# A change to a kernel

A Trainium2 kernel in raw Bass. Each change is traced through the code before it is run; then its result is given, and at the end why.

## The inputs

From the reference program:

~~~python
D_MODEL = 1024
BATCH = 1
SEQ = 1024
DEPTH = 1
MEM_LEN = 256
MIX_WIDTH = D_MODEL
GDN_HEADS = 4
GDN_HEAD_DIM = 128
GDN_WIDTH = GDN_HEADS * GDN_HEAD_DIM
CFM_WIDTH = MIX_WIDTH - GDN_WIDTH
GDN_SHORT_CONV = 4
CHUNK = 64
CFM_KERNEL = 31
XATTN_HEADS = 4
XATTN_HEAD_DIM = D_MODEL // XATTN_HEADS
D_FF = 2816
FFN_CONV = 3
EPS = 1e-6
IN_COLS = 4 * GDN_WIDTH + 2 * GDN_HEADS + 2 * CFM_WIDTH
HG_HEADS = 8
HG_DK = 128
HG_DV = D_MODEL // HG_HEADS
HG_CHUNK = 64
RET_HEADS = 8
RET_DV = D_MODEL // RET_HEADS
RET_DK = RET_DV // 2
RET_CHUNK = 128
ROPE_BASE = 10000.0
HG_Q = HG_HEADS * HG_DK
HG_V = HG_HEADS * HG_DV
RET_Q = RET_HEADS * RET_DK
RET_V = RET_HEADS * RET_DV
SPLITS = [HG_Q, HG_Q, HG_V, HG_V, RET_Q, RET_Q, RET_V, RET_V, D_MODEL, D_MODEL]
D_IN = sum(SPLITS)
_drawn_inputs = setup_inputs
def setup_inputs(seed=0):
    out = dict(first_inputs(seed))
    for name, value in second_inputs(seed + 1).items():
        if name != "x":
            out[name + "_2"] = value
    return out
def setup_inputs(seed=0):
    import zlib
    import numpy as np
    out = dict(_drawn_inputs(seed))
    spreads = {}
    factors = {'cfm_ln_b': 4.79,
     'ffn_conv_b': 4.028,
     'norm_g_2': 7.528,
     'b_ada_2': 7.663,
     'hg_lb_logits_2': 8.0,
     'hg_norm_g_2': 8.0,
     'ret_norm_g_2': 8.0}
    for name, (base, spread) in spreads.items():
        noise = np.random.default_rng([zlib.crc32(name.encode()), seed]).standard_normal(out[name].shape)
        drawn = base * np.exp(spread * noise) if base else spread * noise
        out[name] = __import__('jax').numpy.asarray(drawn.astype(out[name].dtype))
    for name, factor in factors.items():
        out[name] = (out[name] * factor).astype(out[name].dtype)
    return out
~~~

## The kernel

This version passes the check below. Parts that the changes do not touch are left out, as marked.

~~~python
from contextlib import ExitStack
import numpy as np
import concourse.bass as bass
from concourse import mybir
F32 = mybir.dt.float32
F32R = mybir.dt.float32r
I32 = mybir.dt.int32
ACT = mybir.ActivationFunctionType
ALU = mybir.AluOpType
AX_X = mybir.AxisListType.X
P = 128
D = 1024
T = 1024
NT = T // P
NK = D // P
MEM = 256
NM = MEM // P
STRIP = 2048
SC = STRIP // NK
HALF = STRIP // 2
WC = 2 * SC
EPS = 1e-6
GH, GD = 4, 128
# ... lines 24 to 29 left out
FF = 2816
FT = FF // P
FTAPS = 3
FG = FT // 2
LEVELS = 7
HH = 8
RDK = 64
N_K, N_V = D // SC, D // SC
N_CFM = 2 * CW // SC
N_GATE = GW // WC
N_QKV = 3 * GW // SC
# ... lines 41 to 47 stand in the diff
ADA_PARTS = NK // 2
N_HT = 2 * D // SC
N_HI = D // WC
# ... lines 51 to 53 left out
MEM_STRIPS = [("k", j) for j in range(N_K)] + [("v", j) for j in range(N_V)]
DURING_DELTA, _a = [], 0
for _r, _n in enumerate(ADA_JOBS[1:]):
# ... lines 57 to 69 stand in the diff
    FIRST_STRIP[_name] = len(HALVES)
    if _name in RINGS:
        _ring, _since = RINGS[_name], len(SLOT)
# ... lines 73 to 81 stand in the diff
NSTRIPS, NHALVES = len(HALVES), sum(HALVES)
SPLIT_STRIPS = [j for j in range(NSTRIPS) if PART_AT[j] is not None]
Z_HI, Z_RQ, Z_RK, Z_RV, Z_HZ, Z_GA, Z_GB, Z_RZ = 0, 1024, 1536, 2048, 3072, 4096, 5120, 6144
ZW = 7168
class Steps:
    def __init__(self, sem, names, ahead=1, base=0):
        self.sem, self.names, self.n, self.ahead = sem, names.split(), len(names.split()), ahead
        self.next, self.base = 0, base
    def start(self, eng):
        eng.sem_inc(self.sem, self.ahead * self.n)
    def at(self, name, rnd):
        return (rnd + self.ahead) * self.n + (self.names.index(name) + 1 + self.base)
    def done(self, ins, *names):
        for name in names:
            assert self.names[self.next] == name, (self.names[self.next], name)
            self.next = (self.next + 1) % self.n
        ins.then_inc(self.sem, len(names))
def after(eng, steps, name, rnd, back=0):
    eng.wait_ge(steps.sem, steps.at(name, rnd) - back * steps.n)
def prior(eng, steps, name, rnd):
    if rnd >= 0:
        after(eng, steps, name, rnd)
def build(nc, d, out):
    ctx = ExitStack()
    with ctx:
        base = (nc.sbuf_base + 63) // 64 * 64
        top = {"at": base}
        def place(name, shape, dt=F32, at=None):
            at = top if at is None else at
            size = int(np.prod(shape[1:])) * 4
            t = nc.alloc_sbuf_tensor_at(name, shape, dt, offset=at["at"])
            at["at"] += (size + 63) // 64 * 64
            return t
        def sem(name):
            return ctx.enter_context(nc.semaphore(name))
# ... lines 117 to 133 left out
        w_raw = place("w_raw", [P, STRIP])
        w_hi = [place(f"w_hi{s}", [P, HALF], F32R) for s in range(4)]
        w_lo = [place(f"w_lo{s}", [P, HALF], F32R) for s in range(4)]
        act_hi_at = top["at"]
        act_hi = place("act_hi", [P, NK, T], F32R)
        act_lo = place("act_lo", [P, NK, T], F32R)
        ab_at = top["at"]
        ab = place("ab", [P, NT, 2 * GH])
# ... lines 142 to 153 left out
        pp = [ctx.enter_context(nc.psum_tensor(f"pp{i}", [P, 1024], F32)) for i in range(4)]
        def bank(b):
            return pp[b // 2][:, (b % 2) * 512:(b % 2) * 512 + 512]
# ... lines 157 to 164 left out
        w_loaded = [sem(f"w_loaded{h}") for h in range(2)]
        w_split, w_ready, w_used = sem("w_split"), sem("w_ready"), sem("w_used")
# ... lines 167 to 177 left out
        def mixed(x, l, pair=None):
            sz, whole = 1 << l, x[:, :, :]
# ... lines 180 to 185 left out
        def weights_ready(pe, j):
            pe.wait_ge(w_ready, halves_ready(j, HALVES[j]))
        def columns(w, j, k, c, n):
            per = 2 * NK // HALVES[j] // 2
            at = k % per * (HALF // per) + c
            return w[SLOT[PART_AT[j] + k // per]][:, at:at + n]
        freed = [0, 0]
# ... lines 193 to 200 stand in the diff
            ins.then_inc(w_used, 1)
        def product_T(pe, j, mt, dst, n=T, frees=True, acts=None, cols=P):
            hn = min(n, 512)
            high, low = acts or (act_hi, act_lo)
            for k in range(NK):
                for w, both in ((w_hi, (high, low)), (w_lo, (high,))):
                    for a in both:
                        for h in range(n // hn):
# ... lines 209 to 213 left out
                            if frees:
                                begin(last)
                                frees = False
            return last
        def product_rows(pe, j, t, dst, n=WC, first=False, final=False, acts=None, ks=range(NK)):
            high, low = acts or (act_hi, act_lo)
            per = NK // HALVES[j]
            for k in ks:
                if first and k % per == 0:
                    pe.wait_ge(w_ready, halves_ready(j, k // per + 1))
# ... lines 224 to 234 left out
        BLOCK_ONE = ("front", "mixin", "gdn", "mix", "norm_mix", "xq", "xattn", "xo")
        GATE_ONLY = ("hg", "ret", "close")
        class Stage:
            barrier = True
            tables = False
            def __init__(self, name, pe="", act="", dve="", ahead=1, start=None):
# ... lines 241 to 243 left out
                self.acts = Steps(sem(name + "_act"), act, ahead) if act else None
# ... lines 245 to 248 left out
            def buf(self, name, shape, dt=F32):
                t = place(self.name + "_" + name, shape, dt, self.at)
                end = sbuf_end if self.name in BLOCK_ONE else mod_at + 2 * D * 4 if self.name in GATE_ONLY else mod_at
# ... lines 252 to 259 left out
        def sem_steps(name, names):
            return Steps(sem(name), names, 0)
        def carried_on(earlier, names, rounds):
            return Steps(earlier.sem, names, 0, earlier.base + (rounds + earlier.ahead) * earlier.n)
# ... lines 264 to 275 left out
        class ResidualNorm:
# ... lines 277 to 309 left out
            def first(self, act, t):
                F = self.F
                F.done(act.activation(self.sq[:, :], self.y[:, t, :], ACT.Square, accum_out=self.small[:, t, 0:1]), "ssy")
                after(act, F, "ssy", t)
                F.done(act.activation(self.small[:, t, 1:2], self.small[:, t, 0:1], ACT.Sqrt, bias=EPS, scale=1.0 / D), "rty")
            def second(self, act, t):
                S = self.S
                after(act, self.G, "x1", t)
                act.dma_start(x_s[t * P:(t + 1) * P, :], self.y[:, t, :]).then_inc(norm_kept[t], 16)
                if t + self.slots < NT:
                    self.load(act, t + self.slots)
                S.done(act.activation(self.sq[:, :], self.y[:, t, :], ACT.Square, accum_out=self.small[:, t, 3:4]), "ssx")
                after(act, S, "ssx", t)
                S.done(act.activation(self.small[:, t, 4:5], self.small[:, t, 3:4], ACT.Sqrt, bias=EPS, scale=1.0 / D), "rtx")
            def part(self, x, t, i):
                return x[:, 4 * i:4 * i + 4, t * P:(t + 1) * P]
# ... lines 326 to 358 left out
                N.done(dve.scalar_tensor_tensor(xn, self.y[:, t, :], self.small[:, t, 5:6], self.gx[:, :], ALU.mult, ALU.mult), "xn")
# ... lines 360 to 362 left out
            def low(self, dve, t):
                for i in range(2):
                    after(dve, self.H, f"hi{i}", t)
                    self.L.done(dve.tensor_tensor(self.part(act_lo, t, i), self.turned(t, i), self.part(act_hi, t, i).bitcast(F32), ALU.subtract), f"lo{i}")
# ... lines 367 to 373 left out
        def product_half(pe, j, mt, dst, h, frees=False):
# ... lines 375 to 382 left out
        class ProductNorm(Stage):
            barrier = False
            HT = NT // 2
# ... lines 386 to 423 left out
            def act(self, act):
                R, HT = self.norm, self.HT
# ... lines 426 to 512 left out
        def taps(dve, V, name, rnd, dst, src, w, n, bias=None, amid=None):
# ... lines 514 to 559 left out
            def slot(self, u):
                return u % self.SLOTS if u < NT else self.SLOTS + u - NT
# ... lines 562 to 615 left out
                def first(k, h):
                    j = FIRST_STRIP["cfm"] + k
                    if h == 0:
                        weights_ready(pe, j)
                    return product_half(pe, j, 0, self.mixin.dst(k)[:, h * 512:(h + 1) * 512], h, frees=(k == 0 and h == 0))
# ... lines 621 to 649 left out
                def low(u):
                    after(dve, A, f"hi{u}", 0)
                    V.done(dve.tensor_tensor(self.target(False, u), self.turned(u), self.target(True, u).bitcast(F32), ALU.subtract), f"lo{u}")
# ... lines 653 to 726 left out
                def source(c):
                    after(act, self.glus, f"glu{c}", 0)
                    if c:
                        after(act, self.longs, f"tap{c - 1}.{CTAPS - 1}", 0)
                    A.done(act.activation(pp[3][:, :], self.glu[c][:, :], ACT.Copy), f"src{c}")
# ... lines 732 to 771 left out
                def done(last):
                    last.then_inc(self.made, 1)
# ... lines 774 to 851 left out
        def recip_sqrt_refine(dve, A, V, name, rnd, m, y, tmp, extra=1.0):
# ... lines 853 to 937 left out
            def four(self, b):
                return bank(b).rearrange("p (h e) -> p h e", h=GH)
# ... lines 940 to 1596 left out
        class Attention(Stage):
            def __init__(self, queries):
# ... lines 1599 to 1605 left out
                self.exps = Steps(sem("xattn_exps"), "e0 e1 e2 e3")
                self.lows = Steps(sem("xattn_lows"), "lo")
# ... lines 1608 to 1641 left out
            def act(self, act):
# ... lines 1643 to 1645 left out
                def exps(t):
                    after(act, V, "neg", t)
                    if t >= 2:
                        after(act, PE, "pT", t - 2)
                    for h in range(XH):
                        self.exps.done(act.activation(self.p[t % 2][:, h, :], self.score_psum(t)[:, h * MEM:(h + 1) * MEM], ACT.Exp, scale=XD ** -0.5,
                                                      bias=self.st[:, t % 2, 1, h:h + 1], accum_out=self.st[:, t % 2, 2, h:h + 1]), f"e{h}")
# ... lines 1653 to 1662 left out
            def dve(self, dve):
# ... lines 1664 to 1680 left out
                for t in range(NT):
                    if t + 1 < NT:
                        softmax(t + 1)
                    after(dve, A, "hi", t)
                    self.lows.done(dve.tensor_tensor(act_lo[:, :, t * P:(t + 1) * P], pp[2][:, :].rearrange("p (m n) -> p m n", m=NK),
                                                     act_hi[:, :, t * P:(t + 1) * P].bitcast(F32), ALU.subtract), "lo")
# ... lines 1687 to 1745 stand in the diff
                spare = {"at": spare_at}
                x = [place(f"ffn_x{s}", [P, D], F32, spare) for s in range(2)]
                sq, gy = place("ffn_sq", [P, D], F32, spare), place("ffn_gy", [P, D], F32, spare)
                assert spare["at"] <= late_end
                self.at["at"] = self.gates_at + 16 * 4 * 512
# ... lines 1751 to 1806 stand in the diff
                act.wait_ge(w_loaded[r % 2], (r // 2 + 1) * 16)
                act.wait_ge(w_used, USED_BEFORE[q])
                self.down_cast.done(act.activation(w_hi[SLOT[q]][:, :], w_raw[:, r % 2 * HALF:(r % 2 + 1) * HALF], ACT.Copy), "cast")
            def split_down(self, pool, j):
                for i in range(2):
                    r, q = RAW_AT[j] + i, PART_AT[j] + i
                    after(pool, self.down_cast, "cast", 2 * (j - FIRST_STRIP["down"]) + i)
                    pool.tensor_tensor(w_lo[SLOT[q]][:, :], w_raw[:, r % 2 * HALF:(r % 2 + 1) * HALF], w_hi[SLOT[q]][:, :].bitcast(F32), ALU.subtract).then_inc(w_ready, 1)
            def piece(self, x, n):
                return x[n % len(x)][:, :]
            def pe(self, pe):
# ... lines 1818 to 1821 left out
                for i, (r, m) in enumerate(parts):
                    weights_ready(pe, U + r)
                    product_half(pe, U + r, m, pp[2 * r + m][:, 0:512], 0, frees=(i == 0))
                    R.turn(pe, NT // 2 + i)
# ... lines 1826 to 1877 stand in the diff
                    pe.wait_ge(w_ready, halves_ready(FIRST_STRIP["down"] + n // 2, n % 2 + 1))
                    after(pe, self.gls, "lo", n)
                def down(n, u, frees=None):
# ... lines 1881 to 1883 left out
                    for a, b in ((0, 0), (0, 1), (1, 0)):
                        for h in range(2):
                            last = pe.matmul(pp[u][:, h * 512:(h + 1) * 512], g[a][:, u * P:(u + 1) * P], w[b][:, h * 512:(h + 1) * 512],
                                             start=(k == 0 and a == 0 and b == 0), stop=(k == FT - 1 and a == 1))
                            if frees is not None:
                                frees(last)
                                frees = None
                    return last
                for n in range(last_two):
                    c, k = n // FT, n % FT
                    piece_ready(n)
                    for u, t in enumerate(FCHUNKS[c]):
# ... lines 1896 to 1905 stand in the diff
                    if k < FT - 1:
                        self.down_used.done(last, "used")
                for n in range(2):
# ... lines 1909 to 1919 left out
                else:
                    after(eng, self.down_made, "made", FCHUNKS[c][-1])
            def released(self, pe):
# ... lines 1923 to 1937 stand in the diff
                def store(r):
                    after(act, V, "g", r)
                    act.dma_start(hid_s[r * P:(r + 1) * P, :], self.cb[r % 2][:, :]).then_inc(self.hid_stored[r % 2], 16)
                def load(n):
                    if n < len(FCHUNKS) * FT:
# ... lines 1943 to 1946 left out
                        act.dma_start(self.piece(self.graw, n), hid_s[k * P:(k + 1) * P, n // FT * (T // 2):(n // FT + 1) * (T // 2)]).then_inc(self.hid_loaded[n % 4], 16)
                def high(n):
                    if n < len(FCHUNKS) * FT:
                        act.wait_ge(self.hid_loaded[n % 4], self.loaded_before + 16 * (n // 4 + 1))
                        if n >= 2:
                            self.used(act, n - 2)
                        self.ghs.done(act.activation(self.piece(self.gh, n), self.piece(self.graw, n), ACT.Copy), "hi")
# ... lines 1954 to 1998 stand in the diff
                    if c and k == 0:
                        for t in FCHUNKS[c - 1]:
# ... lines 2001 to 2010 left out
                    elif n == 10:
                        for s in range(2):
                            act.wait_ge(self.hid_stored[s], self.stored_before + 16 * FT // 2)
# ... lines 2014 to 2019 left out
                def first(t):
                    after(act, self.kept, "kept", t)
                    N_.first(act, t)
# ... lines 2023 to 2034 left out
            def keep(self, act, t):
                c = [t in tiles for tiles in FCHUNKS].index(True)
# ... lines 2037 to 2061 stand in the diff
                        after(dve, V, "g", r - 1)
                    taps(dve, V, which, r, dst[:, :], sides(r, which)[:, :], lambda k: col(r, which, k), FTAPS, bias=col(r, which, FTAPS))
                def gated(r):
# ... lines 2065 to 2141 stand in the diff
                    if c:
                        for what, t in {1: ((N_.scale, 0),), 3: ((N_.scale, 1),), 5: ((N_.normalise, 0), (N_.scale, 2)), 7: ((N_.normalise, 1), (N_.scale, 3)),
                                        9: ((N_.normalise, 2),), 11: ((N_.normalise, 3),)}.get(k, ()):
# ... lines 2145 to 2147 left out
        class HgInputs(Stage):
# ... lines 2149 to 2169 left out
            def exps(self, act):
                act.wait_ge(self.prep, 2)
                act.activation(self.lb[:, 2:4, :], self.lb[:, 2:4, :], ACT.Exp).then_inc(self.prep, 1)
            def first(self, dve):
                lb = self.lb
                dve.wait_ge(self.loaded, 16)
                dve.tensor_tensor(lb[:, 4, :], lb[:, 0, :], lb[:, 1, :], ALU.max).then_inc(self.prep, 1)
                dve.wait_ge(self.prep, 1)
                dve.tensor_tensor(lb[:, 2:4, :], lb[:, 0:2, :], lb[:, 4:5, :].broadcast_to((P, 2, NK)), ALU.subtract).then_inc(self.prep, 1)
            def second(self, dve):
                lb = self.lb
                dve.wait_ge(self.prep, 3)
                dve.tensor_tensor(lb[:, 5, :], lb[:, 2, :], lb[:, 3, :], ALU.add).then_inc(self.prep, 1)
                dve.wait_ge(self.prep, 4)
                dve.reciprocal(lb[:, 5, :], lb[:, 5, :]).then_inc(self.prep, 1)
                dve.wait_ge(self.prep, 5)
                dve.tensor_tensor(lb[:, 6, :], lb[:, 2, :], lb[:, 5, :], ALU.mult).then_inc(self.prep, 1)
                dve.wait_ge(self.prep, 6)
                dve.tensor_scalar(lb[:, 7, :], lb[:, 6, :], -1.0, 1.0, ALU.mult, ALU.add).then_inc(self.prep, 1)
# ... lines 2189 to 2194 left out
            def pe(self, pe):
                R = self.prev.norm
                for j in range(2 * self.JOBS):
                    h, m = j // NK % 2, j % NK
                    strip = FIRST_STRIP["hf_hq"] + j // 2
# ... lines 2200 to 2211 left out
            def act(self, act):
# ... lines 2213 to 2218 left out
                def store(j, dst, src, done):
                    h, m = j // NK % 2, j % NK
                    act.dma_start(hT_s[dst, m * P:(m + 1) * P, h * 512:(h + 1) * 512], src[j % 4][:, :]).then_inc(done[j % 4], 16)
# ... lines 2222 to 2233 left out
                def silu(j):
                    after(act, self.made, "tile", j + self.JOBS)
                    act.wait_ge(self.qst[j % 4], 16 * (j // 4))
                    self.qs.done(act.activation(self.q[j % 4][:, :], bank(2 * (j % 4)), ACT.Silu), "q")
                    after(act, self.qs, "q", j)
                    store(j, 0, self.q, self.qst)
# ... lines 2240 to 2504 left out
                def halves(x, sz):
                    return x.rearrange("p h n -> p (h n)").rearrange("p (b two n) -> p b two n", two=2, n=sz)
# ... lines 2507 to 2807 left out
        class Closing(Stage):
            HT = NT // 2
# ... lines 2810 to 2890 left out
                def store(t):
                    after(act, self.ndve, "xn", t)
                    act.dma_start(out[t * P:(t + 1) * P, :], self.y[:, t, :]).then_inc(self.stored, 16)
# ... lines 2894 to 2926 left out
            def pe(self, pe):
# ... lines 2928 to 2936 left out
                for k in range(N_GB * self.HT):
                    strip, t = k // self.HT, k % self.HT
# ... lines 2939 to 2950 left out
                for half in range(2):
                    for strip, t in self.out_units(half):
# ... lines 2953 to 2956 left out
                        if k >= 4:
                            pe.wait_ge(self.gated, k - 3)
# ... lines 2959 to 2962 left out
            def dve(self, dve):
# ... lines 2964 to 2982 left out
                def low(t):
                    after(dve, self.highs, "hi", t)
                    self.lows.done(tt(act_lo[:, :, t * P:(t + 1) * P], pp[t % 2][:, :].rearrange("p (h e) -> p h e", h=NK),
                                      act_hi[:, :, t * P:(t + 1) * P].bitcast(F32), ALU.subtract), "lo")
                def add(k, half, strip, t):
# ... lines 2988 to 2992 left out
                    tt(tmp, bank(4 + k % 4), mod[:, 2 * D + strip * WC:2 * D + (strip + 1) * WC], ALU.mult).then_inc(self.gated, 1)
                    if k % (N_OUT * self.HT) == 0:
                        dve.wait_ge(self.x_loaded[half], 16)
                    dve.wait_ge(self.gated, k + 1)
                    tt(y, y, tmp, ALU.add).then_inc(self.added, 1)
                def norm(t):
# ... lines 2999 to 3001 left out
                    self.ndve.done(dve.scalar_tensor_tensor(self.y[:, t, :], self.y[:, t, :], self.small[:, t, 2:3], self.gx[:, :], ALU.mult, ALU.mult), "xn")
# ... lines 3003 to 3026 left out
        front = Front()
        mixin = MixIn()
        delta = DeltaRule(mixin)
        front.mixin, delta.front = mixin, front
        mix = ProductNorm("mix", FIRST_STRIP["out"], d["x"], rows[2], rows[1])
        delta.fill, mix.source, mix.begun = mix, delta, NT // 2
# ... lines 3033 to 3035 left out
        ffn = Ffn(START2, xo, (front, mixin, delta))
# ... lines 3037 to 3042 left out
        block = ctx.enter_context(nc.Block())
        @block.sync
        def _(sp):
            front.load_norm(sp)
            for r in range(NHALVES):
                h = r % 2
                if r == 1:
                    sp.wait_ge(front.loaded[0], 16)
                elif r == 2:
                    sp.wait_ge(front.loaded[NT // 2 - 1], 16)
# ... lines 3053 to 3055 left out
                sp.wait_ge(w_ready, r + 1)
                sp.dma_start(w_raw[:, h * HALF:(h + 1) * HALF], d["weights"][r]).then_inc(w_loaded[h], 16)
        @block.gpsimd
        def _(pool):
            pool.sem_inc(w_ready, 2)
            copies = 0
            for j in SPLIT_STRIPS:
                if j == FIRST_STRIP["cfm"] + 1:
                    after(pool, front.vn, f"xn{NT // 2 - 1}", 0)
                elif j == FIRST_STRIP["out"]:
                    delta.move_mem(pool)
                    delta.add_tiles(pool)
                    pool.wait_ge(w_ready, halves_ready(j, 0))
                elif j == FIRST_STRIP["out"] + 2:
                    pool.wait_ge(delta.last_dve, 2)
# ... lines 3071 to 3079 stand in the diff
                for i in range(HALVES[j]):
                    r, q = RAW_AT[j] + i, PART_AT[j] + i
                    h, s = r % 2, SLOT[q]
                    raw, hi, lo = w_raw[:, h * HALF:(h + 1) * HALF], w_hi[s][:, :], w_lo[s][:, :]
                    pool.wait_ge(w_loaded[h], (r // 2 + 1) * 16)
                    if USED_BEFORE[q]:
                        pool.wait_ge(w_used, USED_BEFORE[q])
                    copies += 1
                    pool.tensor_copy(hi, raw).then_inc(w_split, 1)
                    pool.wait_ge(w_split, copies)
                    pool.tensor_tensor(lo, raw, hi.bitcast(F32), ALU.subtract).then_inc(w_ready, 1)
        @block.tensor
        def _(pe):
# ... lines 3093 to 3102 left out
        def _(act):
# ... lines 3104 to 3114 left out
        def _(dve):
# ... lines 3116 to 3123 left out
def shape_constants():
    f = np.float32
    i = np.arange(P)
    low = np.zeros((P, LEVELS, P), f)
    up = np.zeros((P, LEVELS, P), np.int32)
# ... lines 3129 to 3142 left out
        for half in range(2):
# ... lines 3144 to 3153 left out
def weight_stream(w):
# ... lines 3155 to 3172 left out
    for name, _ in DURING_DELTA:
# ... lines 3174 to 3176 left out
        for half in range(2):
            out += [*strips(w[m][0], 0, N_Q)] if m == "xa_w_q" else [*wide(w[m][0], 0, N_OUT)]
    up, down = w["ffn_w_up"][0], w["ffn_w_down"][0]
    for r in range(FT):
        out += [*strips(np.concatenate([up[:, r * P:(r + 1) * P], up[:, FF + r * P:FF + (r + 1) * P]], axis=1), 0, 1)]
    for _ in FCHUNKS:
        out += [*down.reshape(FT, P, D)]
    hq, hf, hi, hz, rq, rk, rv, rz, ga, gb = np.cumsum([0, D, D, D, D, 512, 512, D, D, D])
# ... lines 3185 to 3188 left out
    for half in range(2):
# ... lines 3190 to 3226 left out
~~~

## The check

Each version is built for the chip and then run in the instruction-level simulator with its race detector on. The run must end, and the outputs must be finite and agree with the reference within bounds. A version can fail by a data race, a semaphore race, a deadlock, NaN or inf, wrong values, a read of memory that it has not written, or a refusal by the build. The simulator fills memory that was never written with NaN and refuses most reads of bytes that still belong to an earlier tile.

## Change 1, to the kernel above

~~~diff
--- before.py
+++ after.py
@@ -41,7 +41,6 @@
 N_AB = 1
 N_OUT = D // WC
 N_Q = D // SC
-FPLAIN = 3
 FCHUNKS = ((0, 1, 2, 3), (4, 5, 6, 7))
 N_DOWN = len(FCHUNKS) * FG
 N_ADA = 3 * D // SC
@@ -57,13 +56,13 @@
     DURING_DELTA += [(f"mem{_r}", 1)] * (_r < len(MEM_STRIPS)) + [(f"ada{_j}", 1) for _j in range(_a, _a + _n)]
     _a += _n
 ORDER = [("cfm", N_CFM), ("ab", N_AB), ("qkv", N_QKV), ("gate", N_GATE), *DURING_DELTA,
-         ("out", 1), ("out_rest", 2 * N_OUT - 1), ("q", 2 * N_Q), ("o", 2 * N_OUT), ("up", FPLAIN), ("up_seven", FT - FPLAIN), ("down", N_DOWN), ("hf_hq", 2 * N_HT),
+         ("out", 1), ("out_rest", 2 * N_OUT - 1), ("q", 2 * N_Q), ("o", 2 * N_OUT), ("up", FT), ("down", N_DOWN), ("hf_hq", 2 * N_HT),
          ("z", N_HI + N_Z), ("gb_late", N_GB), ("out2", 2 * N_OUT)]
 WIDE = ("gate", "out", "out_rest", "o", "z", "gb_late", "out2")
 UNSPLIT = [name for name, _ in DURING_DELTA]
 FIRST_STRIP = {}
 RINGS = {"cfm": (0, 1, 2, 3), "out": (0, 1, 2, 3), "out_rest": (0, 1, 2, 3, 4, 5), "up": (2, 3, 0, 1), "z": (4, 5, 0, 1, 2, 3)}
-HALVES, SLOTS, RAW_AT, PART_AT = [], [], [], []
+HALVES, RAW_AT, PART_AT = [], [], []
 SLOT, USED_BEFORE = [], []
 _ring, _since, _held = RINGS["cfm"], 0, {}
 for _name, _n in ORDER:
@@ -73,9 +72,8 @@
     for _ in range(_n):
         RAW_AT.append(sum(HALVES))
         HALVES.append(4 if _name in WIDE else 2)
-        SLOTS.append(0 if _name in UNSPLIT else 4 if _name == "up_seven" else HALVES[-1])
         PART_AT.append(None if _name in UNSPLIT else len(SLOT))
-        for _ in range(SLOTS[-1]):
+        for _ in range(0 if _name in UNSPLIT else HALVES[-1]):
             SLOT.append(_ring[(len(SLOT) - _since) % len(_ring)])
             USED_BEFORE.append(_held.get(SLOT[-1], 0))
             _held[SLOT[-1]] = len(SLOT)
@@ -193,8 +191,8 @@
         def begin(ins):
             done = SPLIT_STRIPS[freed[0] - 1]
             freed[0] += 1
-            if freed[0] > 1 and SLOTS[done] > freed[1]:
-                ins.then_inc(w_used, SLOTS[done] - freed[1])
+            if freed[0] > 1 and HALVES[done] > freed[1]:
+                ins.then_inc(w_used, HALVES[done] - freed[1])
             freed[1] = 0
         def release(ins):
             freed[1] += 1
@@ -1687,59 +1685,36 @@
         class Ffn(Stage):
             barrier = False
             NORMS = NT // 2
-            X_, Z_, W_ = (4, 5), 6, 7
-            BLOCKS = "A11 S2 S1 S3 A12 A22 S4"
             def __init__(self, start, prev, before):
                 super().__init__("ffn", start=start)
                 self.prev = prev
                 def at(name, shape, where, dt=F32):
                     return place("ffn_" + name, shape, dt, {"at": where})
-                half = [P, NK // 2, T // 2]
-                size = 4 * NK // 2 * T // 2
-                end = start + 6 * size
-                names = ("T2", "T3", "T4")
-                self.T = {n: [at(f"{n}{p}", half, start + (2 * i + k) * size, F32R) for k, p in enumerate(("hi", "lo"))] for i, n in enumerate(names)}
-                self.raw = {n: at(f"{n}raw", half, start + (2 * i + 1) * size) for i, n in enumerate(names)}
-                self.r12, self.r22 = at("r12", half, end), at("r22", half, end + size)
-                self.T["T1"] = [at(f"T1{p}", half, end + (2 + k) * size, F32R) for k, p in enumerate(("hi", "lo"))]
-                self.raw["T1"] = at("T1raw", half, end + 3 * size)
-                rest = {"at": end}
-                self.ua, self.ub = place("ffn_ua", [P, T], F32, rest), place("ffn_ub", [P, T], F32, rest)
-                self.s1, self.u2, self.u3 = (place(f"ffn_{n}", [P, T // 2], F32, rest) for n in ("s1", "u2", "u3"))
-                assert rest["at"] <= end + 2 * size
-                tail = {"at": end + 4 * size}
                 spare = {"at": spare_at}
                 self.ca, self.cb = place("ffn_ca", [P, T], F32, spare), [place(f"ffn_cb{s}", [P, T], F32, spare) for s in range(2)]
-                self.S = [place(f"ffn_S{n}", [P, NK // 2 * P], F32, tail if n < 2 else spare) for n in range(4)]
                 assert spare["at"] <= late_end
-                tail["at"] += 192
+                tail = {"at": start + 4 * NT * D + 16 * 4 * 512}
                 self.w = place("ffn_w", [P, 2 * FT, FTAPS + 1], F32, tail)
                 assert tail["at"] <= sbuf_end
                 later = {"at": start}
                 self.y = place("ffn_y", [P, NT, D], F32, later)
                 self.gates_at = later["at"]
-                pieces = [act_hi_at + 4 * T * k + 2 * T for k in range(NK // 2)] + [act_hi_at + 4 * T * (NK + k) + 2 * T for k in range(NK // 2)]
+                pieces = [self.gates_at + 2 * T * k for k in range(8)]
                 wide = [P, T // 2]
                 self.graw = [at(f"graw{n}", wide, pieces[n]) for n in range(4)]
                 self.gh = [at(f"gh{n}", wide, pieces[4 + n], F32R) for n in range(2)]
                 self.gl = [at(f"gl{n}", wide, pieces[6 + n], F32R) for n in range(2)]
                 front, mixin, delta = before
-                self.first = carried_on(delta.fs, "a0 b0 a1 b1 a2 b2", 4)
-                self.prods = carried_on(delta.ps, "p1 p6 p5 p7 p2 p4 p3", NT)
+                self.first = carried_on(delta.fs, "a0 b0 a1 b1", 4)
+                self.prods = carried_on(delta.ps, "a b", NT)
                 self.down_made = carried_on(front.pn, "made", 1)
                 self.down_used = carried_on(delta.is_, "used", NT)
-                self.halves = carried_on(front.an, "T1 T2 T4 T3", 1)
-                self.outs = carried_on(delta.pa, "s1 c11", NT)
                 self.silus = carried_on(delta.oa, "silu", NT)
-                self.casts = carried_on(delta.ia, self.BLOCKS, NT)
                 self.down_cast = carried_on(mixin.an, "cast", 1)
                 self.kept = carried_on(delta.fa, "kept", 4)
                 self.ghs = sem_steps("ffn_ghs", "hi")
-                self.tsum = carried_on(front.vn, "r12 T1a T1 r22 T2 T4a T4 lo2 lo1 T3 lo3 lo4", 1)
-                self.comb = carried_on(delta.iv, "u2 u3 c22 c21 c12", NT)
                 self.taps = carried_on(delta.ov, "a0 a1 a2 b0 b1 b2 g", NT)
                 self.gls = carried_on(delta.fv, "lo", 4)
-                self.wsum, self.blocks = sem_steps("ffn_wsum", "S1 S2 S3 S4"), sem_steps("ffn_blocks", self.BLOCKS)
                 self.loaded = sem("ffn_loaded")
                 self.hid_stored, self.stored_before = mixin.stored, 16 * 6
                 self.hid_loaded, self.loaded_before = front.loaded, 16 * NT // front.SLOTS
@@ -1751,56 +1726,6 @@
                 self.norm = ResidualNorm(self, self.y, x_s, None, rows[5],
                                          lambda t: ((0, 1), (2, 3), (0, 1), (4, 5), (1, 3), (5, 7), (1, 3), (5, 7))[t], (x, None, sq, gy, mod[:, D:2 * D]), shift=mod[:, 0:D])
                 assert self.at["at"] <= mod_at
-            def strip(self, i):
-                return FIRST_STRIP["up_seven"] + i
-            def slot(self, i, name):
-                n = self.BLOCKS.split().index(name)
-                return PART_AT[self.strip(i)] + n // 2, n % 2
-            def block(self, w, i, name):
-                q, part = self.slot(i, name)
-                return w[SLOT[q]][:, part * HALF // 2:(part + 1) * HALF // 2]
-            def part(self, half, m):
-                return w_raw[:, half * HALF:(half + 1) * HALF].rearrange("p (k m n) -> p k m n", k=NK // 2, m=2)[:, :, m, :]
-            def four(self, x):
-                return x.rearrange("p (k n) -> p k n", k=NK // 2)
-            def source(self, name):
-                return {"A11": self.part(0, 0), "A12": self.part(1, 0), "A22": self.part(1, 1), "S1": self.four(self.S[0][:, :]),
-                        "S2": self.four(self.S[1][:, :]), "S3": self.four(self.S[2][:, :]), "S4": self.four(self.S[3][:, :])}[name]
-            def cast(self, act, i, *names):
-                j = self.strip(i)
-                for name in names:
-                    q, _ = self.slot(i, name)
-                    if name == "A11":
-                        act.wait_ge(w_loaded[0], (RAW_AT[j] // 2 + 1) * 16)
-                    elif name in ("A12", "A22"):
-                        act.wait_ge(w_loaded[1], (RAW_AT[j] // 2 + 1) * 16)
-                    else:
-                        after(act, self.wsum, name, i)
-                    act.wait_ge(w_used, USED_BEFORE[q])
-                    self.casts.done(act.activation(self.four(self.block(w_hi, i, name)), self.source(name), ACT.Copy), name)
-            def split_seven(self, pool, j):
-                i, tt = j - FIRST_STRIP["up_seven"], pool.tensor_tensor
-                A11, A21, A12, A22 = (self.part(h, m) for h in range(2) for m in range(2))
-                S1, S2, S3, S4 = (self.four(x[:, :]) for x in self.S)
-                if i == 0:
-                    after(pool, self.prev.norm.N, "xn", NT - 1)
-                else:
-                    after(pool, self.blocks, "S4", i - 1)
-                for half in range(2):
-                    pool.wait_ge(w_loaded[half], (RAW_AT[j] // 2 + 1) * 16)
-                self.wsum.done(tt(S1, A21, A22, ALU.add), "S1")
-                after(pool, self.wsum, "S1", i)
-                self.wsum.done(tt(S2, S1, A11, ALU.subtract), "S2")
-                self.wsum.done(tt(S3, A11, A21, ALU.subtract), "S3")
-                after(pool, self.wsum, "S2", i)
-                self.wsum.done(tt(S4, A12, S2, ALU.subtract), "S4")
-                after(pool, self.wsum, "S4", i)
-                for name in self.BLOCKS.split():
-                    after(pool, self.casts, name, i)
-                    self.blocks.done(tt(self.four(self.block(w_lo, i, name)), self.source(name), self.four(self.block(w_hi, i, name)).bitcast(F32), ALU.subtract), name)
-                    if name in ("A11", "A22"):
-                        after(pool, self.blocks, name, i)
-                        pool.sem_inc(w_ready, 1)
             def cast_down(self, act, m):
                 j, i = FIRST_STRIP["down"] + m // 2, m % 2
                 r, q = RAW_AT[j] + i, PART_AT[j] + i
@@ -1826,52 +1751,11 @@
                 R.ready(pe, 1)
                 for i, (r, m) in enumerate(parts):
                     self.first.done(product_half(pe, U + r, m, pp[2 * r + m][:, 512:1024], 1, frees=(i == 2)), f"{'ab'[m]}{r}")
-                for m in range(2):
-                    after(pe, V, "ab"[m] + "2", 0)
-                    weights_ready(pe, U + 2)
-                    self.first.done(product_T(pe, U + 2, m, pp[m], frees=(m == 0)), "ab"[m] + "2")
-                high, low = 0, 512
-                def product(i, name, dst, block, acts, start, stop, frees=None):
-                    after(pe, self.blocks, block, i)
-                    hi, lo = self.block(w_hi, i, block), self.block(w_lo, i, block)
-                    for k in range(NK // 2):
-                        for w, a in ((hi, acts[0]), (hi, acts[1]), (lo, acts[0])):
-                            last = pe.matmul(bank(dst), w[:, k * P:(k + 1) * P], a[:, k, :], start=(start and k == 0 and w is hi and a is acts[0]),
-                                             stop=(stop and k == NK // 2 - 1 and w is lo), skip_group_check=True)
-                            if frees is not None:
-                                frees(last)
-                                frees = None
-                    self.prods.done(last, name)
-                def plain(k, h):
-                    return tuple(x[:, k * NK // 2:(k + 1) * NK // 2, h * T // 2:(h + 1) * T // 2] for x in (act_hi, act_lo))
-                def whole(x):
-                    return tuple(part[:, :, :] for part in x)
-                for i in range(FT - FPLAIN):
-                    X = self.X_[i % 2]
-                    if i == 0:
-                        after(pe, V, "b2", 1)
-                    prior(pe, self.outs, "c11", i - 2)
-                    product(i, "p1", X, "A11", plain(0, 0), True, True, frees=begin)
-                    prior(pe, self.comb, "c21", i - 1)
-                    if i == 0:
-                        after(pe, self.tsum, "lo2", 0)
-                    product(i, "p6", self.Z_, "S2", whole(self.T["T2"]), True, True)
-                    prior(pe, self.comb, "c12", i - 1)
-                    if i == 0:
-                        after(pe, self.tsum, "lo1", 0)
-                    product(i, "p5", self.W_, "S1", whole(self.T["T1"]), True, True, frees=release)
-                    if i == 0:
-                        after(pe, self.tsum, "lo3", 0)
-                    after(pe, self.comb, "u2", i)
-                    product(i, "p7", self.Z_, "S3", whole(self.T["T3"]), False, True)
-                    after(pe, self.outs, "s1", i)
-                    product(i, "p2", X, "A12", plain(1, 0), False, True, frees=release)
-                    if i == 0:
-                        after(pe, self.tsum, "lo4", 0)
-                    after(pe, self.comb, "u3", i)
-                    product(i, "p4", self.Z_, "A22", whole(self.T["T4"]), False, True)
-                    after(pe, self.comb, "c22", i)
-                    product(i, "p3", self.W_, "S4", plain(1, 1), False, True, frees=release)
+                for r in range(2, FT):
+                    for m in range(2):
+                        after(pe, V, "ab"[m] + "2", r - 2)
+                        weights_ready(pe, U + r)
+                        self.prods.done(product_T(pe, U + r, m, pp[2 * (r % 2) + m], frees=(m == 0)), "ab"[m])
                 N_ = self.norm
                 last_two = len(FCHUNKS) * FT - 2
                 def piece_ready(n):
@@ -1896,10 +1780,9 @@
                         if k == 0 and c:
                             after(pe, self.kept, "kept", FCHUNKS[c - 1][u])
                         elif k == 0 and u < 2:
-                            after(pe, V, "b2", 2)
+                            after(pe, V, "b2", FT - 2)
                         elif k == 0:
-                            after(pe, self.outs, "c11", FT - FPLAIN - 1)
-                            after(pe, self.comb, "c12", FT - FPLAIN - 1)
+                            after(pe, V, "b2", FT - 1)
                         last = down(n, u, (begin, release)[n % 2] if u == 0 else None)
                         if k == FT - 1:
                             self.down_made.done(last, "made")
@@ -1923,15 +1806,11 @@
                 after(pe, self.kept, "kept", NT - 1)
             def act(self, act):
                 V, R, N_ = self.taps, self.prev.norm, self.norm
-                SEVEN = FT - FPLAIN
                 for t in range(NT // 2, NT):
                     R.high(act, t)
                 act.dma_start(self.w[:, :, :], d["ffn_cols"]).then_inc(self.loaded, 16)
                 self.bounds.load(act)
                 R.settled(act)
-                def halves(name, step):
-                    after(act, self.tsum, step, 0)
-                    self.halves.done(act.activation(self.T[name][0][:, :, :], self.raw[name][:, :, :], ACT.Copy), name)
                 def silu(r):
                     after(act, V, "a2", r)
                     self.silus.done(act.activation(self.ca[:, :], self.ca[:, :], ACT.Silu), "silu")
@@ -1954,45 +1833,19 @@
                 def cast_down(m):
                     if m < len(FCHUNKS) * FT:
                         self.cast_down(act, m)
-                halves("T1", "T1")
-                halves("T2", "T2")
-                silu(0)
-                self.bounds.exps(act)
-                halves("T4", "T4")
-                store(0)
-                halves("T3", "T3")
-                self.cast(act, 0, "A11", "S2", "S1", "S3")
-                silu(1)
-                store(1)
-                for i in range(SEVEN):
-                    r, more = FPLAIN + i, i + 1 < SEVEN
-                    if i == 0:
-                        self.cast(act, 0, "A12", "A22")
-                    self.cast(act, i, "S4")
-                    after(act, self.prods, "p1", i)
-                    if i:
-                        after(act, self.comb, "c21", i - 1)
-                    self.outs.done(act.activation(self.s1[:, :], bank(self.X_[i % 2]), ACT.Copy), "s1")
-                    if more:
-                        self.cast(act, i + 1, "A11", "S2")
-                    else:
+                for r in range(FT - 1):
+                    silu(r)
+                    if r == 0:
+                        self.bounds.exps(act)
+                    store(r)
+                    if r == FT - 3:
                         for n in range(4):
                             load(n)
                         cast_down(0)
-                    silu(r - 1)
-                    if more:
-                        self.cast(act, i + 1, "S1", "S3")
-                    else:
+                    elif r == FT - 2:
+                        cast_down(1)
                         high(0)
                         high(1)
-                        cast_down(1)
-                    after(act, self.prods, "p2", i)
-                    after(act, V, "a2", r - 1)
-                    self.outs.done(act.activation(self.ua[:, 0:T // 2], bank(self.X_[i % 2]), ACT.Copy), "c11")
-                    store(r - 1)
-                    if more:
-                        self.cast(act, i + 1, "A12", "A22")
-                    else:
                         cast_down(2)
                 for n in range(len(FCHUNKS) * FT):
                     c, k = n // FT, n % FT
@@ -2037,25 +1890,19 @@
                 after(act, self.down_made, "made", t)
                 self.kept.done(act.activation(self.y[:, t, :], pp[t - FCHUNKS[c][0]][:, :], ACT.Copy), "kept")
             def dve(self, dve):
-                V, R, N_, C, S = self.taps, self.prev.norm, self.norm, self.comb, self.tsum
-                SEVEN, tt = FT - FPLAIN, dve.tensor_tensor
+                V, R, N_, tt = self.taps, self.prev.norm, self.norm, dve.tensor_tensor
                 R.settled(dve)
                 dve.wait_ge(self.loaded, 16)
                 def sides(r, which):
-                    if r < FPLAIN:
-                        return pp[2 * (r % 2) + "ab".index(which)]
-                    return {"a": self.ua, "b": self.ub}[which]
+                    return pp[2 * (r % 2) + "ab".index(which)]
                 def col(r, which, k):
                     return self.w[:, r + "ab".index(which) * FT, k:k + 1]
                 def conv(r, which):
                     dst = self.ca if which == "a" else self.cb[r % 2]
-                    if r < FPLAIN:
+                    if r < 2:
                         after(dve, self.first, f"{which}{r}", 0)
-                    elif which == "a":
-                        after(dve, C, "c12", r - FPLAIN)
-                        after(dve, self.outs, "c11", r - FPLAIN)
                     else:
-                        after(dve, C, "c21", r - FPLAIN)
+                        after(dve, self.prods, which, r - 2)
                     if which == "b" and r >= 2:
                         dve.wait_ge(self.hid_stored[r % 2], self.stored_before + 16 * (r // 2))
                     if which == "a" and r:
@@ -2065,77 +1912,26 @@
                     after(dve, self.silus, "silu", r)
                     after(dve, V, "b2", r)
                     V.done(tt(self.cb[r % 2][:, :], self.ca[:, :], self.cb[r % 2][:, :], ALU.mult), "g")
-                def combine(i, name):
-                    s1, z, w, n = self.s1[:, :], bank(self.Z_), bank(self.W_), T // 2
-                    after(dve, self.prods, {"u2": "p6", "u3": "p7", "c22": "p5", "c21": "p4", "c12": "p3"}[name], i)
-                    if name == "u2":
-                        after(dve, self.outs, "s1", i)
-                    elif name == "c22":
-                        after(dve, C, "u3", i)
-                    elif name == "c12":
-                        after(dve, C, "u2", i)
-                    a, b, dst = {"u2": (s1, z, self.u2[:, :]), "u3": (s1, z, self.u3[:, :]), "c22": (self.u3[:, :], w, self.ub[:, n:T]),
-                                 "c21": (s1, z, self.ub[:, 0:n]), "c12": (self.u2[:, :], w, self.ua[:, n:T])}[name]
-                    C.done(tt(dst, a, b, ALU.add), name)
-                def plain(x, k, h):
-                    return x[:, k * NK // 2:(k + 1) * NK // 2, h * T // 2:(h + 1) * T // 2].bitcast(F32)
-                def step(name, dst, a, b, op, *before):
-                    for x in before:
-                        after(dve, S, x, 0)
-                    S.done(tt(dst, a, b, op), name)
-                def tlow(n):
-                    after(dve, self.halves, f"T{n}", 0)
-                    hi, lo = self.T[f"T{n}"]
-                    S.done(tt(lo[:, :, :], self.raw[f"T{n}"][:, :, :], hi[:, :, :].bitcast(F32), ALU.subtract), f"lo{n}")
-                T1, T2, T3, T4 = (self.raw[f"T{n}"][:, :, :] for n in range(1, 5))
-                r12, r22 = self.r12[:, :, :], self.r22[:, :, :]
-                after(dve, R.L, "lo1", NT - 1)
-                step("r12", r12, plain(act_hi, 0, 1), plain(act_lo, 0, 1), ALU.add)
-                step("T1a", T1, r12, plain(act_hi, 0, 0), ALU.subtract, "r12")
-                step("T1", T1, T1, plain(act_lo, 0, 0), ALU.subtract, "T1a")
-                step("r22", r22, plain(act_hi, 1, 1), plain(act_lo, 1, 1), ALU.add)
-                step("T2", T2, r22, T1, ALU.subtract, "T1", "r22")
-                conv(0, "a")
-                step("T4a", T4, plain(act_hi, 1, 0), T2, ALU.subtract, "T2")
-                step("T4", T4, T4, plain(act_lo, 1, 0), ALU.add, "T4a")
-                self.bounds.first(dve)
-                conv(0, "b")
-                gated(0)
-                tlow(2)
-                tlow(1)
-                step("T3", T3, r22, r12, ALU.subtract)
-                tlow(3)
-                tlow(4)
-                conv(1, "a")
-                self.bounds.second(dve)
-                conv(1, "b")
-                gated(1)
                 def low(n):
                     after(dve, self.ghs, "hi", n)
                     self.gls.done(tt(self.piece(self.gl, n), self.piece(self.graw, n), self.piece(self.gh, n).bitcast(F32), ALU.subtract), "lo")
-                for i in range(SEVEN):
-                    r = FPLAIN + i
-                    if i:
-                        combine(i - 1, "c12")
-                    conv(r - 1, "a")
-                    combine(i, "u2")
-                    conv(r - 1, "b")
-                    combine(i, "u3")
-                    combine(i, "c22")
-                    gated(r - 1)
-                    if i == SEVEN - 1:
-                        low(0)
-                        low(1)
-                    combine(i, "c21")
-                combine(SEVEN - 1, "c12")
+                for r in range(FT - 1):
+                    conv(r, "a")
+                    conv(r, "b")
+                    gated(r)
+                    if r == 0:
+                        self.bounds.first(dve)
+                    elif r == 1:
+                        self.bounds.second(dve)
+                low(0)
+                low(1)
                 conv(FT - 1, "a")
+                conv(FT - 1, "b")
                 for n in range(len(FCHUNKS) * FT):
                     c, k = n // FT, n % FT
                     if n and n + 1 < len(FCHUNKS) * FT:
                         low(n + 1)
-                    if n == 1:
-                        conv(FT - 1, "b")
-                    elif n == 2:
+                    if n == 2:
                         gated(FT - 1)
                     if c == 1 and k == 0:
                         dve.wait_ge(mod_loaded, 16)
@@ -3071,9 +2867,6 @@
                 elif j == FIRST_STRIP["z"]:
                     after(pool, ffn.norm.L, "lo1", NT - 1)
                     ffn.norm.settled(pool)
-                if FIRST_STRIP["up_seven"] <= j < FIRST_STRIP["down"]:
-                    ffn.split_seven(pool, j)
-                    continue
                 if FIRST_STRIP["down"] <= j < FIRST_STRIP["hf_hq"]:
                     ffn.split_down(pool, j)
                     continue
~~~

### Trace

1. The hunks in order.
 - Constants: `FPLAIN` goes; ORDER has one `("up", FT)`, 22 strips of 2 halves. `SLOTS` goes, and HALVES is used for slots and in `begin`.
 - Ffn.__init__: T, raw, r12, ua, ub and S go. `w` moves to start + 4·NT·D + 32768. `pieces` move from act_hi/act_lo to gates_at. `first` has 4 names, `prods` is "a b".
 - The seven-product helpers go.
 - PE: plain products for r = 2..21 into pp[2·(r%2)+m]; the down waits change.
 - ACT and DVE: plain loops over r; the last conv runs before the n loop.
 - Pool: the up_seven branch goes.

2. Weight slots. Ring (2,3,0,1) gives up0 slots 2,3, up1 0,1, up20 2,3, up21 0,1, and down0 2,3. `begin` runs at up0 h=0, at up1 h=1 (i==2), at m=0 of each r≥2, and at each even down n. Each call increments w_used by HALVES of the strip before, 2, with `freed[1]` at 0. For up1, does h=1 i=2 free up0 too early? This assumes left-out `parts` is (0,0),(0,1),(1,0),(1,1), as `frees=(i == 2)` already required; up0's four half products then precede it, and the Trainium skill states that matmuls complete in program order. In down, n=1 adds 1 through `release` and n=2 adds 2−1. The totals equal the slot count used for USED_BEFORE.

3. Pool. Up strips now take the generic path: tensor_copy, `w_split` at `copies`, tensor_tensor, one w_ready per half. `copies` counts only these copies, so the added 38 increments and 38 waits agree. Pool reads `w_raw` and SBUF slots only. The removed wait on prev norm "xn" protected S, which is gone.

4. PE banks. r=2 writes pp[0] after "a2" 0 and pp[1] after "b2" 0. r=3 writes pp[2], pp[3] after a2/b2 of round 1. r=21 waits on round 19, which used the same pair. Each write follows the last tap read of its bank. Down: u<2 uses pp[0], pp[1], last read at r=20, and waits `"b2", FT - 2` = 20. u=2,3 wait 21. Both are correct.

5. Counts. `prods` is done in the order a, b for r=2..21, rounds 0..19; conv waits round r−2, 19 at r=21. `first` is done a0 b0 a1 b1 once, and conv(0), conv(1) wait on those. V expects a0 a1 a2 b0 b1 b2 g: loop conv a, conv b, gated to r=20, then conv(21,a), conv(21,b), and gated at n==2. The order asserts hold.

6. ca and cb. conv(r,"a") waits "g" r−1 before writing ca. silu waits "a2" r. gated waits silu and b2. conv(21,"b") waits hid_stored[1] at `stored_before` + 16·10; stores 1,3,..,19 give exactly ten. Nothing is reused early.

7. Can ACT block for ever before its n loop? At r=19, cast_down(0) wants slot 2, held by up20 and freed at PE's first up21 matmul. That matmul wants a2 19, already done because store(19) waited on g 19, and up21's weights. Pool needs slots 0,1 from up19, freed at up20, whose waits are on round 18. This closes. At r=20, cast_down(1) wants slot 3, freed by the same event. cast_down(2) wants slot 0, freed at down n=0 u=0. PE there needs b2 20, w_ready of down half 0, and "lo" 0. DVE low(0) needs high(0), issued before cast_down(2). The cycle is open.

8. n loop. DVE low(2) at n=1 needs hi 2, hence used 0, hence PE u=2,3 past b2 21. conv(21,"b") now precedes the loop, so this wait is met; leaving it at n==1 would have locked. silu(21) lies in left-out lines and waits only on a2 21.

9. Bounds. DVE first() follows gated(0); ACT exps follows silu(0) and waits prep 2. DVE second() follows gated(1) and needs prep 3. ACT store(0) and silu(1) come after exps, and exps needs only first(). No loop arises and prep values have one source each.

10. Memory. NT·D·4 = 32768, so y is start..+32768, pieces are +32768..+49152, w is +65536..+66240. `self.at["at"]` is also gates_at+32768 = +65536, so anything the left-out ResidualNorm lines place starts on w. Can a norm statistic overwrite w while taps read it? The first statistic follows `kept` 0, which follows down_made 0 at n=21. PE had passed b2 21 at n=0 u=2, and every tap precedes b2 21. DVE reads of w are over. The only doubt is an early load into such a buffer, whose lines are left out; the printed tuple puts x, sq, gy in spare and gx in mod.

11. The w DMA itself is issued before `R.settled(act)`. At the old place it was at +86208; now it lands at +65536, possibly inside the prev stage's region. It follows R.high for tiles 4..7, so all xn and their transposes are behind it, leaving the y stores in flight as the live reads. Whether xo's y covers +65536 is in left-out lines. Nothing printed puts it there.

12. Pieces at gates_at: loads follow `R.settled(act)`. Region +32768..+49152 was T4 before, written early in this stage, so no preloaded lb sits there. If the next stage reuses gates_at, its stores follow its own PE products, which follow the last down matmul and thus every hi and lo. The loads of rows 0..3 are issued after store(19).

13. act_hi and act_lo are now read by PE through up21. The norm's writes there in chunk 1 come behind down_made and so behind those matmuls. Products are plain three-term splits, so accuracy does not fall; each output uses start on the first k as product_T did for up2.

14. Weighing: slots, banks, semaphore rounds and waits all close. The riskiest access is the moved w under the norm's statistics, closed by `after(pe, V, "b2", FT - 1)` ahead of down_made; the early w DMA against xo's y stores stays as residual risk. The forecast is a pass.

Verdict before the run: it passes the check (chance of passing: 77 in 100).

### Result

The version passed the check. It also gave the right result on a Trainium2 chip.

## Why change 1 passed

A near version failed with a data race:

~~~text
RaceCondition: Single-core race (core 0)
WRITE(ffn_graw0_202) without proper synchronization with prior op READ(act_hi_70) which is PE instruction #5725, but this WRITE is only synchronized with PE instructions through #5719. The current op is SDMA packets on HWDGE queue of Activation (qActDynamicHW) engines 0,1,2,3,4,5,6,7,8,9,10,11,12,13,14,15 (#132 on engine 0).
Prior Instruction I-8670 :  PE Matmult out=[dt.float32@pp0_set+512:[[1024, 128], [1, 512]]] in=[dt.float32r@act_hi_70_set+512:[[8192, 128], [1, 512]], dt.float32r@w_lo2_68_set:[[1024, 128], [1, 128]]] start_tensor_calc=False stop_tensor_calc=False tile_size=(128, 128) tile_position=(0, 0) 
[cut]
~~~

From that version to this one:

~~~diff
--- before.py
+++ after.py
@@ -1700,5 +1700,5 @@
                 self.y = place("ffn_y", [P, NT, D], F32, later)
                 self.gates_at = later["at"]
-                pieces = [act_hi_at + 4 * T * k + 2 * T for k in range(NK // 2)] + [act_hi_at + 4 * T * (NK + k) + 2 * T for k in range(NK // 2)]
+                pieces = [self.gates_at + 2 * T * k for k in range(8)]
                 wide = [P, T // 2]
                 self.graw = [at(f"graw{n}", wide, pieces[n]) for n in range(4)]
@@ -1927,11 +1927,10 @@
                 low(1)
                 conv(FT - 1, "a")
+                conv(FT - 1, "b")
                 for n in range(len(FCHUNKS) * FT):
                     c, k = n // FT, n % FT
                     if n and n + 1 < len(FCHUNKS) * FT:
                         low(n + 1)
-                    if n == 1:
-                        conv(FT - 1, "b")
-                    elif n == 2:
+                    if n == 2:
                         gated(FT - 1)
                     if c == 1 and k == 0:
~~~

The easiest thing to break was the memory of the gate pieces. With 22 plain up strips, `product_T` reads all of `act_hi` and `act_lo` through the last strip. ACT issues `load(0)` to `load(3)` right after `store(19)`. That store waits for "g" of round 19, which orders the loads behind PE's products of strip 19, not behind those of strips 20 and 21.

The near version still placed `graw0` at `act_hi_at + 4 * T * k + 2 * T`, which is columns 512 to 1023 of k = 0. Its message names that write against a PE read of `act_hi` at +512 with `w_lo2` into pp0. Slot 2 and pp0 belong to even strips, so this is likely strip 20, m = 0. In the loop order of `product_T` such a read is the sixth matmul of a product, and 5725 is six past 5719.

The passing version has `pieces = [self.gates_at + 2 * T * k for k in range(8)]`, 16384 bytes directly behind `y`, where no up product reads. The kernel before the change could keep the old places because its seven products read only `plain(0, 0)`, `plain(1, 0)` and `plain(1, 1)`, never the quarter that held the pieces. The rule, that a write must be ordered behind earlier reads of the same bytes, comes from the message.

The trace in hindsight. The forecast was right. Step 12 checked the new places and step 13 noted "act_hi and act_lo are now read by PE through up21", but neither joined the two: why the pieces had to leave `act_hi` was never said, and step 14 ranked `w` as the riskiest access instead.

Step 2 is false in "Each call increments w_used by HALVES of the strip before, 2": at up0 the strip before is the last "o", which is wide and has 4 halves. The increment there is 4 minus `freed[1]`, whose value rests on left-out lines.

Steps 10 and 11 rested on left-out lines of ResidualNorm and of the previous stage. The simulator found no race for the early `w` DMA in this run; the correct chip result does not prove its ordering.

To carry over. When a scheme that skips part of a buffer is replaced by one that reads all of it, check every other tile placed in the skipped part, and compare its first write with the new last read.
